# A change to a kernel

A Trainium2 kernel in raw Bass. Each change is traced through the code before it is run; then its result is given, and at the end why.

## The inputs

From the reference program:

~~~python
D_MODEL = 1024
BATCH = 1
SEQ = 1024
DEPTH = 1
ML_H = 4
ML_HD = D_MODEL // 8
ML_W = ML_H * ML_HD
ML_CONV = 4
ML_CHUNK = 64
ATT_H = 8
ATT_KV = 2
ATT_HD = 64
ATT_W = ATT_H * ATT_HD
WINDOW = 128
ATT_BLOCK = WINDOW
ROPE_THETA = 10000.0
MIX_W = ML_W + ATT_W
IN_COLS = 4 * ML_W + 2 * ML_H + ATT_W + 2 * ATT_KV * ATT_HD
D_FF = 2816
FFN_CONV = 3
N_MOD = 6
RMS_EPS = 1e-6
HEAD_DIM = 64
N_Q_HEADS = 8
N_KV_HEADS = 2
Q_PER_KV = N_Q_HEADS // N_KV_HEADS
ATTN_WIDTH = N_Q_HEADS * HEAD_DIM
KV_WIDTH = N_KV_HEADS * HEAD_DIM
ROPE_PAIRS = HEAD_DIM // 4
Q_BLOCK = 128
POOL_WINDOWS = (2, 4, 8, 16)
N_POOL_GROUPS = len(POOL_WINDOWS)
POOL_WIDTH = D_MODEL - ATTN_WIDTH
POOL_GROUP_DIM = POOL_WIDTH // N_POOL_GROUPS
MIX_WIDTH = ATTN_WIDTH + POOL_WIDTH
IN_WIDTH = ATTN_WIDTH + 2 * KV_WIDTH + POOL_WIDTH
D_FF_2 = ((8 * D_MODEL // 3 + 255) // 256) * 256
GRID_W = 64
EPS = 1e-6
_drawn_inputs = setup_inputs
def setup_inputs(seed=0):
    out = dict(first_inputs(seed))
    for name, value in second_inputs(seed + 1).items():
        if name != "x":
            out[name + "_2"] = value
    return out
def setup_inputs(seed=0):
    import zlib
    import numpy as np
    out = dict(_drawn_inputs(seed))
    spreads = {}
    factors = {'pre_mix_g': 3.751,
     'ml_conv_b': 8.0,
     'ml_i_b': 200.0,
     'ml_norm_g': 7.46,
     'attn_sinks': 8.0,
     'attn_norm_g': 4.042,
     'post_mix_g': 3.787,
     'pre_ffn_g': 2.773,
     'ffn_conv_b': 6.994,
     'post_ffn_g': 3.962,
     'norm1_g_2': 2.774,
     'q_norm_g_2': 8.0,
     'k_norm_g_2': 8.0,
     'pool_b_2': 6.442,
     'pool_scale_2': 3.127,
     'norm2_g_2': 7.709}
    for name, (base, spread) in spreads.items():
        noise = np.random.default_rng([zlib.crc32(name.encode()), seed]).standard_normal(out[name].shape)
        drawn = base * np.exp(spread * noise) if base else spread * noise
        out[name] = __import__('jax').numpy.asarray(drawn.astype(out[name].dtype))
    for name, factor in factors.items():
        out[name] = (out[name] * factor).astype(out[name].dtype)
    return out
~~~

## The kernel

This version passes the check below. Parts that the changes do not touch are left out, as marked.

~~~python
import math
from contextlib import ExitStack
import concourse.bass as bass
from concourse import mybir
F32 = mybir.dt.float32
F32R = mybir.dt.float32r
ALU = mybir.AluOpType
ACT = mybir.ActivationFunctionType
AX = mybir.AxisListType
P = 128
D = 1024
T = 1024
DK = D // P
NB = T // P
# ... lines 15 to 17 left out
ML_H = 4
ML_W = ML_H * P
GATE_COL = 4 * ML_W
# ... lines 21 to 27 left out
N_IN = 22
# ... lines 29 to 48 left out
class At:
    def __init__(self, off, i=None, per=0):
        self.off, self.i, self.per = off, i, per
    def __add__(self, k):
        return At(self.off + k, self.i, self.per)
    def val(self, mul=1, add=0):
        return self.off * mul + add if self.i is None else self.i * (self.per * mul) + (self.off * mul + add)
    def half(self, mul=1, add=0):
        return At(self.off // 2, self.i, self.per // 2).val(mul, add)
# ... lines 58 to 69 left out
        self.eng, self.sem, self.n, self.box = eng, sem, start[0], start
# ... lines 71 to 74 left out
    def wait(self, back=0):
# ... lines 76 to 80 left out
def block_kernel(nc, a, out):
    ctx = ExitStack()
    with ctx:
# ... lines 84 to 86 left out
        def sem(name):
            if name not in sems:
                sems[name] = cleared.pop() if cleared else ctx.enter_context(nc.semaphore(name))
            return sems[name]
# ... lines 91 to 115 left out
        with nc.sbuf_tensor("chunk_work", [P, DK * T], F32) as chunk_work:
            pass
        hhi = sb("hhi", [P, DK, T], F32R)
# ... lines 119 to 121 left out
        cbuf = sb("cbuf", [P, 4, T])
# ... lines 123 to 143 left out
        spill = nc.dram_tensor("spill", (P, 6, T), F32, kind="Internal").ap()
        q_parts = nc.dram_tensor("query_parts", (P, NB, 4, 2, P), F32, kind="Internal").ap()
        loaded = [sem("weights_loaded0"), sem("weights_loaded1")]
        hi_done, lo_done = sem("weights_hi"), sem("weights_lo")
        used = sem("tiles_multiplied")
        up_free = sem("up_free")
# ... lines 150 to 152 left out
        def load(sp, w, src):
# ... lines 154 to 158 left out
            sp.dma_start(dst, src).then_inc(loaded[w.off % RAW], 16)
        def split_hi(act, w):
            act.wait_ge(loaded[w.off % RAW], w.half(16, 16))
            act.wait_ge(used, w.val(add=1))
            nc.scalar.activation(whi[:, w.off % RING, :], raw[:, w.off % RAW, :], ACT.Copy).then_inc(hi_done, 1)
# ... lines 164 to 167 left out
        def split_hi_half(act, w, part, gate, n, done):
# ... lines 169 to 172 left out
            else:
                act.wait_ge(used, w.val(add=1))
# ... lines 175 to 185 left out
        def multiplied(eng, w):
            eng.wait_ge(used, w.val(add=1 + RING))
        def columns(w_dram, j, skip=0):
            return w_dram[0].rearrange("(k p) c -> p k c", p=P)[:, :, bass.ds(j.val(P, skip), P)]
        def ff_source(w, base, wg, wv, v0, wd):
# ... lines 191 to 199 left out
            if kind < 4:
                j = At(pair + kind // 2, w.i, per)
                return columns(wg, j) if kind % 2 == 0 else columns(wv, j, v0)
            return wd[0][bass.ds(At(pair + kind - 4, w.i, per).val(P), P), :]
        def tile_source(w):
# ... lines 205 to 211 stand in the diff
                return ff_source(w, T_FF, a["w_up"], a["w_up"], FF, a["w_down"])
            if o < T_OUT2:
                r = o - T_IN2
                return columns(a["w_in_2"], w + ((4 if r < 2 else 5 if r < 5 else -5 if r < 9 else -3) - T_IN2))
            if o < T_FF2:
                return columns(a["w_out_2"], w + (-T_OUT2))
            return ff_source(w, T_FF2, a["w_gate_2"], a["w_up_2"], 0, a["w_down_2"])
        def product(pe, acc, w):
# ... lines 220 to 229 left out
            mm.then_inc(used, 1)
        def half(h):
            return slice(h * HALF, (h + 1) * HALF)
        def product_by_tiles(pe, acc, w, between, passed=None):
            s = w.off % RING
            pe.wait_ge(lo_done, w.val(add=1 + RAW))
            for k in range(DK):
# ... lines 237 to 244 left out
                if k == DK - 1:
                    mm.then_inc(used, 1)
                elif passed:
                    mm.then_inc(passed, 1)
        def product_half(acc, w, h, ks=range(DK)):
# ... lines 250 to 268 left out
        def pair_products(pe, w, op_lo, u0, after_two=None):
            for t in range(2):
                pe.wait_ge(up_free, u0 + t + 1)
# ... lines 272 to 302 left out
        par_turned, par_copied, c_done = sem("params_turned"), sem("params_copied"), sem("c_turned")
# ... lines 304 to 308 left out
        ADA_FIRST = 2
# ... lines 310 to 322 left out
        LN_EXP = "natural_log_exp_and_others"
        def coef_col(c, k):
            return coef[:, 8 * c + k:8 * c + k + 1]
        class Norm:
# ... lines 327 to 337 left out
            def sp(self, sp):
                if self.park:
                    if self.y is not None:
                        sp.wait_ge(self.x_sum, DK)
                    sp.dma_start(x_park, self.src).then_inc(self.parked, 16)
# ... lines 343 to 346 left out
            def act(self, act):
# ... lines 348 to 357 left out
                for k in range(DK):
                    act.wait_ge(self.scaled, last * DK + k + 1)
                    if self.shift is None:
                        ins = nc.scalar.activation(hhi[:, k, :], cbuf[:, k % 2, :], ACT.Copy)
                    else:
                        ins = nc.scalar.activation(hhi[:, k, :], cbuf[:, k % 2, :], ACT.Identity, bias=self.shift(k))
# ... lines 364 to 373 left out
            def dve(self, dve):
                src, y, last = self.src, self.y, self.rounds - 1
# ... lines 376 to 389 left out
                for k in range(DK + 1):
# ... lines 391 to 396 left out
                    if k >= 1:
                        j = k - 1
                        dve.wait_ge(self.op_hi, j + 1)
                        if self.shift is None:
                            ins = nc.vector.tensor_tensor(hlo[:, j, :], cbuf[:, j % 2, :],
                                                          hhi[:, j, :].bitcast(F32), ALU.subtract)
                        else:
                            ins = nc.vector.scalar_tensor_tensor(
# ... lines 405 to 410 left out
        with nc.Block("setup") as block:
            @block.gpsimd
            def _(pool):
# ... lines 414 to 436 left out
            def _(sp):
# ... lines 438 to 458 left out
                for g in range(2):
                    src = a["w_in"][0].rearrange("(k p) c -> p k c", p=P)[:, :, GATE_COL + 4 * g:GATE_COL + 4 * g + 4]
# ... lines 461 to 464 left out
            def _(pe):
# ... lines 466 to 502 left out
            def _(act):
# ... lines 504 to 509 left out
                for name, k in PAR_ROWS:
                    if not name.startswith("pad"):
                        src = srcs[name] if name in srcs else a[name].rearrange("a (j p) -> (a j) p", p=P)
# ... lines 513 to 533 left out
            def _(dve):
# ... lines 535 to 562 left out
        class HalfNorm:
# ... lines 564 to 594 left out
            def columns(self, r, k, h):
                return slice(0, T) if r == 0 and k < self.full else half(h)
# ... lines 597 to 646 left out
            def dve_operands(self, dve, h, ks):
                tok, n0 = half(h), h * DK
                for k in ks:
# ... lines 650 to 657 left out
                    if k >= 1:
                        j = k - 1
                        dve.wait_ge(self.op_hi, n0 + j + 1)
                        if self.shift is None:
                            ins = nc.vector.tensor_tensor(hlo[:, j, tok], cbuf[:, j % 2, tok],
                                                          hhi[:, j, tok].bitcast(F32), ALU.subtract)
                        else:
                            ins = nc.vector.scalar_tensor_tensor(
# ... lines 666 to 668 left out
            def act_operands(self, act, h, ks):
                tok = half(h)
                for k in ks:
                    act.wait_ge(self.scaled, h * DK + k + 1)
                    if self.shift is None:
                        ins = nc.scalar.activation(hhi[:, k, tok], cbuf[:, k % 2, tok], ACT.Copy)
                    else:
                        ins = nc.scalar.activation(hhi[:, k, tok], cbuf[:, k % 2, tok], ACT.Identity, bias=self.shift(k))
                    ins.then_inc(self.op_hi, 1)
            def park(self, sp):
                for h in range(2):
                    sp.wait_ge(self.x_sum, (h + 1) * DK)
                    sp.dma_start(x_park[:, :, half(h)], self.src[:, :, half(h)]).then_inc(self.parked, 16)
            def pe_quad(self, pe, w, early=None):
# ... lines 683 to 687 left out
                for h in range(2):
                    tok = half(h)
                    for k in range(DK):
# ... lines 691 to 695 left out
                        for t in range(2):
# ... lines 697 to 701 left out
                            if h == 1 and k == DK - 1:
                                mm.then_inc(used, 1)
                    for t in (2, 3):
# ... lines 705 to 712 left out
                        if h == 1:
                            mm.then_inc(used, 1)
        qk, vt = ar(0, DK, T), ar(32, ML_H, T)
        hml = qk[:, 0:ML_H, :]
# ... lines 717 to 721 left out
        late_rows = (6 - ADA_FIRST) * DK
        LATE_FROM = 8
        row_z, row_i, row_a, row_w, row_m, row_c = (
            arena[0:ML_H, kb * 256:kb * 256 + T] for kb in (32, 36, 40, 44, 60, 64))
        col_space = gateF[:, :, :].rearrange("p a b -> p (a b)")
        cols = col_space[:, 0:P].rearrange("p (a c h) -> p a c h", a=4, h=ML_H)
        decay = col_space[:, P:P + ML_H * NB].rearrange("p (h c) -> p h c", c=NB)
        m0 = small[0:ML_H, 44:52]
        rows_dram = nc.dram_tensor("gate_rows", (ML_H, T), F32, kind="Internal").ap()
        gains_dram = nc.dram_tensor("gain_rows", (ML_H, T), F32, kind="Internal").ap()
        gains_stored = sem("gain_rows_stored")
        KEY_SCALE = math.log(float(P) ** -0.5)
        tap, conv, conv_step = sem("ml_tap"), sem("ml_conv"), sem("ml_conv_step")
        spilled = [sem(f"spilled{i}") for i in range(4)]
        tables_in, raw_copied, rotated, rope_step = (sem("rope1_" + x) for x in ("tables", "copied", "rotated", "steps"))
        query_hi, query_lo = sem("query_hi"), sem("query_lo")
        hi_stored = [sem("query_hi_stored0"), sem("query_hi_stored1")]
# ... lines 739 to 743 left out
        gate_sum, gate_row, rows_stored = sem("gate_sum"), sem("gate_rows"), sem("gate_rows_stored")
        g_dve, g_act, g_pe = sem("gates_vector"), sem("gates_scalar"), sem("gates_turned")
# ... lines 746 to 760 stand in the diff
        def tok(c):
            return slice(c * P, (c + 1) * P)
        def exponents(dve, c):
            dve.wait_ge(rows_in[c // 2], 16)
            nc.vector.tensor_tensor(row_bc[:, :, tok(c)], row_bc[:, :, tok(c)],
                                    causal[:, :].unsqueeze(1).to_broadcast([P, ML_H, P]), ALU.add).then_inc(masked, 1)
        def exponentials(act, c):
            act.wait_ge(masked, c + 1)
            for h in range(ML_H):
                ins = nc.scalar.activation(row_bc[:, h, tok(c)], row_bc[:, h, tok(c)], ACT.Exp, bias=cols[:, 0, c, h:h + 1])
            ins.then_inc(decayed, 1)
        def in_sp(sp):
# ... lines 773 to 775 left out
            for t in range(4, N_IN + 4):
                load(sp, At(t), tile_source(At(t)))
                for n in late_at(t - 2):
                    if n == 0:
                        sp.wait_ge(rope_step, 3 * len(ROPED))
                    if n >= 3:
# ... lines 782 to 788 stand in the diff
                        two = slice(c * P, (c + 2) * P)
                        sp.dma_start(row_bc[:, :, two], rows_dram[:, two].partition_broadcast(P))\
# ... lines 791 to 794 left out
        def in_pe(pe):
# ... lines 796 to 814 left out
            for t in range(2, N_IN):
                pe.wait_ge(up_free, t + 1)
# ... lines 817 to 835 left out
        def in_act(act):
            norm_mix.act(act)
            act.wait_ge(gate_loaded, 32)
            nc.scalar.activation(gateR[:, 0, :, :], gateF[:, :, :], ACT.Copy).then_inc(gate_hi, 1)
            for t in range(2):
                split_hi(act, At(t + AHEAD))
            for t in range(N_IN):
                if t >= 2:
                    split_hi(act, At(t + AHEAD))
                if 4 <= t < 8:
                    n = t - 4
                    act.wait_ge(rope_step, 3 * n + 6)
                    if n >= 2:
# ... lines 849 to 857 stand in the diff
                if kind == "qkv":
                    if t >= 4:
                        act.wait_ge(spilled[t % 4], 16)
                    nc.scalar.activation(c, acc, ACT.Copy).then_inc(up_free, 1)
                    act.wait_ge(up_free, t + 3)
                    act.sem_inc(raw_copied, 1)
                elif kind == "conv":
                    if t < 10:
                        act.wait_ge(spilled[t % 4], 48 if t >= 8 else 32)
                    elif t < 12:
                        act.wait_ge(hi_stored[t % 2], 64)
                        act.wait_ge(query_lo, 4)
                    nc.scalar.activation(c, acc, ACT.Identity, scale=conv_w(t - 6, 3),
                                         bias=par_col("ml_conv_b", t - 6)).then_inc(tap, 1)
# ... lines 872 to 882 stand in the diff
                if t == 1:
                    act.wait_ge(gate_sum, 1)
# ... lines 885 to 888 left out
                if t == 2:
                    act.wait_ge(g_dve, 4)
                    nc.scalar.activation(row_a, row_a, ACT.Exp, scale=-1.0).then_inc(g_act, 1)
                    act.wait_ge(g_act, 1)
                    nc.scalar.activation(row_a, row_a, ACT.Ln, bias=onesF[0:ML_H, 0:1]).then_inc(g_act, 1)
                if t == 5:
                    act.wait_ge(g_dve, 12)
                    nc.scalar.activation(row_w, row_w, ACT.Exp).then_inc(g_act, 1)
                    nc.scalar.activation(row_z, row_z, ACT.Exp).then_inc(g_act, 1)
                    nc.scalar.activation(row_m, row_m, ACT.Exp, scale=-1.0).then_inc(g_act, 1)
        def in_dve(dve):
            n = [0]
            def link(ins):
                ins.then_inc(g_dve, 1)
                n[0] += 1
                dve.wait_ge(g_dve, n[0])
# ... lines 905 to 916 left out
            def gates_first():
                nc.vector.memset(row_c, 1.0).then_inc(g_dve, 1)
                n[0] += 1
                dve.wait_ge(g_dve, n[0])
# ... lines 921 to 946 left out
            for t in range(N_IN):
# ... lines 948 to 957 left out
                if kind_of(t) == "conv":
                    acc, c = up[t % 2], cbuf[:, t % 4, :]
                    dve.wait_ge(tap, t - 5)
                    for d in (1, 2, 3):
                        if d > 1:
                            dve.wait_ge(conv_step, 2 * (t - 6) + d - 1)
                        nc.vector.scalar_tensor_tensor(out=c[:, d:T], in0=acc[:, 0:T - d], scalar=conv_w(t - 6, 3 - d),
                                                       in1=c[:, d:T], op0=ALU.mult, op1=ALU.add)\
                          .then_inc(up_free if d == 3 else conv_step, 1)
                if t == 7:
# ... lines 968 to 970 left out
                    nc.vector.tensor_copy(decay[:, :, :].rearrange("p h c -> p (h c)"),
                                          gates_out[:, P:P + ML_H * NB]).then_inc(g_dve, 1)
# ... lines 973 to 978 left out
                        dve.wait_ge(late_reduced, seg - 1)
                    add_ada_row(late_acc[seg % 2], late_row[m % 3], k).then_inc(late_added, 1)
# ... lines 981 to 988 stand in the diff
                    for c, gain, seg in ((1, "post_mix_g", 2), (2, "pre_ffn_g", 4), (3, "post_ffn_g", 5)):
                        gains(c, gain, seg)
        def in_pool(pool):
            for t in range(2):
# ... lines 993 to 996 left out
                pool.dma_start(spill[:, 4 + t, :], cbuf[:, t, :]).then_inc(spilled[t], 16)
            def query(n):
# ... lines 999 to 1002 left out
                store_query(pool, n, 0, hi.bitcast(F32), hi_stored[n % 2])
                pool.wait_ge(query_lo, n + 1)
                store_query(pool, n, 1, c, spilled[t % 4])
            query(0)
            pool.wait_ge(g_dve, 8)
            pool.dma_start(rows_dram, row_a).then_inc(rows_stored, 16)
            query(1)
            query(2)
# ... lines 1011 to 1019 stand in the diff
        VA = P + 1
        work_at = [0]
        def work(*shape):
            n, at = math.prod(shape), work_at[0]
# ... lines 1024 to 1033 stand in the diff
        THREE = 3 * VA
        ps_main = [up[0][:, i * HALF:i * HALF + THREE].rearrange("p (h b) -> p h b", b=VA) for i in range(2)]
# ... lines 1036 to 1038 left out
        ps_s, ps_t = heads(down[1][:, 0:512]), heads(down[1][:, 512:1024])
# ... lines 1040 to 1045 left out
            sp.dma_start(gain_rows[c % 3], gains_dram[:, c * P:(c + 1) * P].partition_broadcast(P)).then_inc(gains_in[c % 3], 16)
        qa = ar(16, 4, T)
# ... lines 1048 to 1077 stand in the diff
                if c >= 3:
                    pool.wait_ge(c_main, c - 1)
                nc.gpsimd.tensor_tensor(gained[c % 2], qk[:, 0:ML_H, tok(c)], gain_rows[c % 3], ALU.mult).then_inc(c_gained, 1)
            def values(c):
                pool.wait_ge(c_tokens, c + 1)
                if c >= 2:
                    pool.wait_ge(c_update, c - 1)
                nc.gpsimd.tensor_tensor(value_w[c % 2], value_tok[c % 2],
# ... lines 1086 to 1093 stand in the diff
            multiplied(pool, At(N_IN - 1))
            nc.gpsimd.memset(value_tok[0][:, :, P:VA], 1.0)
# ... lines 1096 to 1103 left out
            keys.pool_zeros(pool)
# ... lines 1105 to 1111 left out
        def chunk_act(act, keys):
            def tokens(c):
# ... lines 1114 to 1117 left out
                if c < NB - 1:
                    nc.scalar.activation(key_tok[c % 2], ps_k, ACT.Copy)
# ... lines 1120 to 1128 stand in the diff
                v = stats[c % 2][1]
                act.wait_ge(c_sq, c + 1)
# ... lines 1131 to 1138 stand in the diff
            for c in range(NB):
                if c + 2 < NB:
# ... lines 1141 to 1154 stand in the diff
                mm.then_inc(c_turned, 1)
            def update(c):
# ... lines 1157 to 1161 left out
                for h in range(ML_H):
                    mm = nc.tensor.matmul(update_of(h), key_tok[c % 2][:, h, :], value_w[c % 2][:, h, :],
                                          start=True, stop=True)
                mm.then_inc(c_update, 1)
            def outputs(c):
                pe.wait_ge(c_weights, c + 1)
# ... lines 1168 to 1175 left out
                for h in range(ML_H):
                    mm = nc.tensor.matmul(main_of(c, h), weights_[c % 2][:, h, :], value_tok[c % 2][:, h, :],
# ... lines 1178 to 1182 left out
            def turn_back(c):
                pe.wait_ge(c_scaled, c + 1)
                if c:
                    pe.wait_ge(c_done, c)
                for h in range(ML_H):
                    mm = nc.tensor.transpose(ps_t[:, h, :], scaled[c % 2][:, h, :], identF[:, :])
                mm.then_inc(c_out, 1)
# ... lines 1190 to 1196 stand in the diff
            update(0)
            for c in range(NB):
# ... lines 1199 to 1205 left out
            pe.wait_ge(kv_in[1], 16)
            keys.pe(pe)
            turn_back(NB - 2)
            return lambda: turn_back(NB - 1)
        def chunk_dve(dve, keys):
            def weigh(c):
# ... lines 1212 to 1215 left out
                nc.vector.tensor_tensor(weights_[c % 2], row_bc[:, :, tok(c)], ps_s, ALU.mult).then_inc(c_weights, 1)
# ... lines 1217 to 1219 left out
            def new_state(c):
                old, new = state[c % 2], state[(c + 1) % 2]
                dve.wait_ge(c_update, c + 1)
                if c == 0:
                    nc.vector.tensor_copy(new[:, 0:3, :], ps_update)
                    ins = nc.vector.tensor_copy(new[:, 3, :], ps_last_update)
                else:
                    dve.wait_ge(c_state, c)
                    for h in range(ML_H):
                        ins = nc.vector.scalar_tensor_tensor(out=new[:, h, :], in0=old[:, h, :],
                                                             scalar=decay[:, h, c:c + 1], in1=update_of(h),
                                                             op0=ALU.mult, op1=ALU.add)
                ins.then_inc(c_state, 1)
            def denominators(c):
                r, low = stats[c % 2][0], cols[:, 3, c, :]
                parts = ((slice(0, 3), ps_main[c % 2][:, :, P]), (slice(3, 4), last_head[c % 2][:, P:VA]))
                dve.wait_ge(c_last, c + 1)
                for hs, d in parts:
                    nc.vector.tensor_tensor(r[:, hs], d, low[:, hs], ALU.max).then_inc(c_den, 1)
                for i, (hs, d) in enumerate(parts):
                    dve.wait_ge(c_den, 5 * c + i + 1)
                    nc.vector.scalar_tensor_tensor(out=r[:, hs], in0=d, scalar=-1.0, in1=r[:, hs], op0=ALU.mult,
                                                   op1=ALU.max).then_inc(c_den, 1)
                dve.wait_ge(c_den, 5 * c + 4)
                nc.vector.reciprocal(r, r).then_inc(c_den, 1)
            def scale(c):
                r, v = stats[c % 2]
                dve.wait_ge(c_rstd, c + 1)
                if c >= 2:
                    dve.wait_ge(c_out, c - 1)
                nc.vector.tensor_tensor(v, v, r, ALU.mult).then_inc(c_scaled_by, 1)
                dve.wait_ge(c_scaled_by, c + 1)
                nc.vector.tensor_tensor(scaled[c % 2][:, 0:3, :], ps_main[c % 2][:, :, 0:P],
                                        v[:, 0:3].unsqueeze(2).to_broadcast([P, 3, P]), ALU.mult)
                nc.vector.tensor_scalar(scaled[c % 2][:, 3, :], last_head[c % 2][:, 0:P], v[:, 3:4], None, ALU.mult)\
                  .then_inc(c_scaled, 1)
# ... lines 1256 to 1262 stand in the diff
            weigh(1)
            for c in range(NB):
# ... lines 1265 to 1279 stand in the diff
        cos_t, sin_t = ar(40, T), ar(44, T)
        gflat = gateR[:, :, :, :].rearrange("p i a b -> p (i a b)")
        hflat, lflat = hhi[:, :, :].rearrange("p k t -> p (k t)"), hlo[:, :, :].rearrange("p k t -> p (k t)")
        def attention(name, full, stage, ka, va):
# ... lines 1284 to 1286 left out
            ptile = ML_H * P
# ... lines 1288 to 1312 left out
            S = {x: sem(f"{name}_{x}") for x in names}
            sink_neg, sink_pos = down[1][:, HALF:HALF + 8], down[1][:, HALF + 8:HALF + 16]
            class Keys:
                def act_key(self, act, g, r):
                    nc.scalar.activation(khh[64 * r:64 * r + 64, g, pad:kn], ka[64 * g:64 * g + 64, :],
                                         ACT.Copy).then_inc(S["keys"], 1)
# ... lines 1319 to 1323 left out
                def act_values(self, act):
                    act.wait_ge(S["vturned"], 1)
                    nc.scalar.activation(vall[:, pad // P:, :, 64:128], self.turned(), ACT.Copy).then_inc(S["vhi"], 1)
# ... lines 1327 to 1329 left out
                def pool_key(self, pool, g):
                    pool.wait_ge(S["keys"], 2 * g + 2)
# ... lines 1332 to 1338 left out
                def dve_keys(self, dve, g):
                    dve.wait_ge(S["keys"], 2 * g + 2)
                    nc.vector.tensor_tensor(klo[0:64, g, pad:kn], ka[64 * g:64 * g + 64, :],
                                            khh[64 * g:64 * g + 64, g, pad:kn].bitcast(F32), ALU.subtract).then_inc(S["klo"], 1)
# ... lines 1343 to 1350 left out
            lead = stage(Keys())
            ps_t = down[0]
            ps_o = [down[1][:, 0:512], down[1][:, 512:1024] if full else down[1][:, 0:512]]
            def query_blocks(eng, ahead, body):
                ahead()
                body(At(0), True)
                with eng.Fori(0, 3) as i:
                    body(At(1, i, 2), True)
                    body(At(2, i, 2), True)
                body(At(7), False)
# ... lines 1361 to 1397 left out
            q_in = [[sem(f"{name}_queries{j}_{b}") for b in range(2)] for j in range(parts)]
            first_block = At(0)
            with nc.Block(name) as block:
                @block.sync
                def _(sp):
                    def fetch(n):
                        q = qsts[n.off % 2].rearrange("p j s t -> p (j s t)").bitcast(F32)
                        w = 1024 // parts
                        src = q_parts[:, bass.ds(n.val(), 1), :, :, :].rearrange("p n j s t -> p (n j s t)")
                        ge(sp, S["scores"], unit(n, 0), -per_n)
                        if n.off == 1:
                            sp.wait_ge(S["scores"], 1)
                        for j in range(parts):
                            if full and n.off == 0 and n.i is None:
                                lead.sp_query(sp, j)
                            sp.dma_start(q[:, j * w:(j + 1) * w], src[:, j * w:(j + 1) * w]).then_inc(q_in[j][n.off % 2], 16)
# ... lines 1414 to 1421 stand in the diff
                        n, e = norm(n, e)
                        u, sl = unit(n, e), e % 2
                        act.wait_ge(S["neg_max"], u.val(add=1))
                        ge(act, S["turned"], At(2 * u.off, u.i, 2 * u.per), -2)
                        if full:
                            nc.scalar.activation(prob[sl], up[sl][:, :], ACT.Exp, scale=SC, bias=st[:, sl, 4:5],
                                                 accum_out=st[:, sl, 8:9]).then_inc(S["exp"], 1)
                        else:
                            for r in range(4):
                                nc.scalar.activation(prob[sl][:, r * wk:(r + 1) * wk], up[sl][:, r * wk:(r + 1) * wk],
                                                     ACT.Exp, scale=SC, bias=st[:, sl, 4 + r:5 + r],
# ... lines 1433 to 1435 left out
                    def ahead():
                        lead.act(act)
                        exponentials(At(0), 0)
                    def body(n, more):
                        for e in range(per_n):
# ... lines 1441 to 1447 left out
                            for h in range(2):
                                act.wait_ge(S["turned"], u.val(2, h + 1))
                                nc.scalar.activation(half_of(pths[(e // units) % 2], e, h), half_src(h),
                                                     ACT.Copy).then_inc(S["p_hi"], 1)
# ... lines 1452 to 1460 left out
                    def take_out(n, gr, g):
                        act.wait_ge(S["pv"], gr.val(add=1))
                        for half in range(2):
                            o_ = ps_o[side(gr)][0:64, :].rearrange("p (j s t) -> p j s t", s=2, t=P)[:, :, half, :]
                            ins = nc.scalar.activation(qa[64 * half:64 * half + 64, 2 * g:2 * g + 2, tokens(n)], o_,
                                                       ACT.Copy)
                        ins.then_inc(S["out"], 1)
                    def copy_out(gr):
                        act.wait_ge(S["pv"], gr.val(add=1))
                        ge(act, S["out"], gr)
                        nc.scalar.activation(otmp[0:64, :], ps_o[side(gr)][64:128, :], ACT.Copy).then_inc(S["out_copy"], 1)
                    query_blocks(act, ahead, body)
                @block.gpsimd
                def _(pool):
# ... lines 1475 to 1483 left out
                    def body(n, more):
# ... lines 1485 to 1499 left out
                def _(pe):
                    def scores(n, e, first=False):
# ... lines 1502 to 1514 left out
                        else:
                            mask = 0 if n.off == 0 and n.i is None else 1
                            keys = bass.ds(n.val(P), 2 * P)
# ... lines 1518 to 1529 left out
                    def turn(n, e):
                        u, sl = unit(n, e), e % 2
                        pe.wait_ge(S["scaled"], u.val(add=1))
                        for h in range(2):
                            ge(pe, S["p_lo"], At(2 * u.off + h, u.i, 2 * u.per), -1)
                            for k in range(4):
                                src = prob[sl][:, (4 * h + k) * P:(4 * h + k + 1) * P] if full else \
# ... lines 1537 to 1573 left out
                    def body(n, more):
# ... lines 1575 to 1593 left out
                def _(dve):
# ... lines 1595 to 1628 left out
                    def outputs(n, gr, g):
                        dve.wait_ge(S["out_copy"], gr.val(add=1))
                        for half in range(2):
                            o_ = ps_o[side(gr)][0:64, :].rearrange("p (j s t) -> p j s t", s=2, t=P)[:, :, half, :]
                            t_ = otmp[0:64, :].rearrange("p (j s t) -> p j s t", s=2, t=P)[:, :, half, :]
                            ins = nc.vector.tensor_tensor(qa[64 * half:64 * half + 64, 2 * g:2 * g + 2, tokens(n)],
                                                          o_, t_, ALU.add)
                        ins.then_inc(S["out"], 1)
# ... lines 1637 to 1646 left out
                    def body(n, more):
                        for e in range(per_n):
                            if full and n.off == 0 and n.i is None:
                                lead.dve_unit(dve, e)
# ... lines 1651 to 1660 left out
                    query_blocks(dve, ahead, body)
        lasting = ("weights_loaded0", "weights_loaded1", "weights_hi", "weights_lo", "tiles_multiplied", "up_free",
                   "dve_step", "spilled0", "spilled1", "spilled2", "spilled3", "gate_rows_stored", "gain_rows_stored",
                   "query_hi_stored0", "query_hi_stored1")
        used_up = [n for n in sems if n not in lasting]
# ... lines 1666 to 1674 stand in the diff
                self.keys.act_values(act)
                act.wait_ge(c_done, NB)
                for i in range(2):
                    act.wait_ge(spilled[i], 64)
            def pool(self, pool):
                in_pool(pool)
                chunk_pool(pool, self.keys)
                pool.wait_ge(c_done, NB)
            def pe(self, pe):
                in_pe(pe)
                self.last_turn = chunk_pe(pe, self.keys)
# ... lines 1686 to 1688 left out
            def dve(self, dve):
                in_dve(dve)
                chunk_dve(dve, self.keys)
                dve.wait_ge(c_done, NB)
            def dve_second(self, dve):
                self.keys.dve_values(dve)
        attention("attn", False, FirstLead, cbuf[:, 2, :], cbuf[:, 3, :])
        class Mix:
# ... lines 1697 to 1703 left out
            def act(self, act):
                def hi(j):
                    nc.scalar.activation(hhi[:, j, :], self.tile(j), ACT.Copy).then_inc(self.op_hi, 1)
# ... lines 1707 to 1709 left out
                for j in range(4):
                    nc.scalar.activation(cbuf[:, j, :], self.tile(4 + j), ACT.Square).then_inc(self.squared, 1)
# ... lines 1712 to 1716 left out
                nc.scalar.activation(r, down[1][:, :], ACT.Ln, bias=eps, scale=1.0 / 512).then_inc(self.log_done, 1)
                act.wait_ge(self.log_done, 1)
                nc.scalar.activation(r, r, ACT.Exp, scale=-0.5).then_inc(self.rstd_done, 1)
# ... lines 1720 to 1753 left out
            def sp(self, sp):
                sp.wait_ge(self.lead.op_lo, DK)
                sp.dma_start(xt, x_park).then_inc(self.back, 16)
                for t in range(4, DK + 4):
                    load(sp, At(self.base + t), tile_source(At(self.base + t)))
# ... lines 1759 to 1855 left out
        def feed_forward(name, base, y, conv_gelu, lead, norm, tail=None, next_w=None, finish=None):
# ... lines 1857 to 1903 left out
            def sp_program(sp):
                def fetch(w):
                    load(sp, w, tile_source(w))
# ... lines 1907 to 2289 left out
        class Pooling:
# ... lines 2291 to 2294 left out
            def sp(self, sp):
                sp.dma_start(edge_t, a["edge"]).then_inc(self.loaded, 16)
                sp.dma_start(pool_wt, a["pool_w_2"][0].rearrange("g c d -> c g d")).then_inc(self.loaded, 16)
# ... lines 2298 to 2343 left out
            def act(self, act, g):
                act.wait_ge(self.product_done, g + 1)
                nc.scalar.activation(pool_u[:, g, :], down[g % 2][:, :], ACT.Identity, bias=coef[:, 32 + g:33 + g],
                                     scale=par_col("pool_scale_2", g)).then_inc(self.biased, 1)
# ... lines 2348 to 2364 left out
            def sp(self, sp):
                ffn1.sp(sp)
                sp.wait_ge(used, T_IN2 + RING)
                pooling.sp(sp)
                sp.dma_start(cos_t, a["rope"][:, 2, :]).then_inc(tables, 16)
                sp.dma_start(sin_t, a["rope"][:, 3, :]).then_inc(tables, 16)
                for t in range(4, N_IN2 + 4):
                    load(sp, At(t + T_IN2), tile_source(At(t + T_IN2)))
                    if t >= 11:
                        self.store(sp, t - 11)
# ... lines 2375 to 2671 left out
            def sp(self, sp):
                for b in range(NB):
                    sp.wait_ge(self.copied, b + 1)
                    if b >= NB // 2:
                        sp.wait_ge(self.other, b - NB // 2 + 1)
                    sp.dma_start(out_v[b], rows[:, b, :]).then_inc(self.stored, 16)
                sp.wait_ge(self.stored, 16 * NB)
        ffn2 = feed_forward("ffn2", T_FF2, xt, False, out2, norm2_2, finish=Output())
        with nc.Block("ffn2") as block:
            @block.sync
            def _(sp):
                ffn2.sp(sp)
            @block.tensor
            def _(pe):
                ffn2.pe(pe)
            @block.scalar
            def _(act):
                ffn2.act(act)
            @block.vector
            def _(dve):
                ffn2.dve(dve)
            @block.gpsimd
            def _(pool):
# ... lines 2695 to 2731 left out
~~~

## The check

Each version is built for the chip and then run in the instruction-level simulator with its race detector on. The run must end, and the outputs must be finite and agree with the reference within bounds. A version can fail by a data race, a semaphore race, a deadlock, NaN or inf, wrong values, a read of memory that it has not written, or a refusal by the build. The simulator fills memory that was never written with NaN and refuses most reads of bytes that still belong to an earlier tile.

## Change 1, to the kernel above

~~~diff
--- before.py
+++ after.py
@@ -205,7 +205,8 @@
             o = w.off
             if o < T_OUT:
                 r = o - T_IN
-                return columns(a["w_in"], w + (20 if r < 2 else 14 if r < 6 else -6), 8 if r < 6 else 0)
+                shift = 20 if r < 2 else 14 if r < 6 else -6 if r < 14 else -2 if r < 18 else -10
+                return columns(a["w_in"], w + shift, 8 if r < 6 else 0)
             if o < T_FF:
                 return columns(a["w_out"], w + (-T_OUT))
             if o < T_IN2:
@@ -746,15 +747,16 @@
         gates_out = down[1]
         ROPED = (0, 2, 3, 4, 5)
         def kind_of(t):
-            return "qkv" if t < 6 else "conv" if t < 14 else "v" if t < 18 else "o"
+            return "qkv" if t < 6 else "conv" if t < 14 else "o" if t < 18 else "v"
         def chunks(row):
             return row.rearrange("h (c t) -> h c t", t=P)
         def conv_w(j, tapno):
             return par[:, PAR["ml_conv_w"] + 8 * tapno + j:PAR["ml_conv_w"] + 8 * tapno + j + 1]
         def late_at(t):
-            return range(max(0, 3 * (t - LATE_FROM)), max(0, min(late_rows, 3 * (t - LATE_FROM + 1))))
+            return range(max(0, 4 * (t - LATE_FROM)), max(0, min(late_rows, 4 * (t - LATE_FROM + 1))))
         def late_closed(t):
             return [n // DK for n in late_at(t) if n % DK == DK - 1]
+        EXP_FROM = 18
         row_bc = ar(48, ML_H, T)
         rows_in = [sem(f"chunk_rows{i}") for i in range(NB // 2)]
         masked, decayed = sem("chunk_exponents"), sem("chunk_exponentials")
@@ -782,7 +784,7 @@
                         sp.wait_ge(late_added, n - 2)
                     sp.dma_start(late_row[n % 3], ada_rows(ADA_FIRST + n // DK, n % DK))\
                       .then_inc(late_loaded[n % 3], 16)
-                if t == N_IN + 2:
+                if t == N_IN - 1:
                     sp.wait_ge(rows_stored, 16)
                     sp.wait_ge(late_reduced, 6 - ADA_FIRST)
                     for c in range(0, NB, 2):
@@ -849,9 +851,11 @@
                         act.wait_ge(hi_stored[n % 2], 32)
                         act.wait_ge(query_lo, n - 1)
                     nc.scalar.activation(query_hi_of[n % 2], cbuf[:, (t - 2) % 4, :], ACT.Copy).then_inc(query_hi, 1)
-                if t >= N_IN - 2:
-                    act.wait_ge(g_dve, 13)
-                    for c in range(4 * (t - N_IN + 2), 4 * (t - N_IN + 3)):
+                if t in (EXP_FROM + 1, EXP_FROM + 2):
+                    if t == EXP_FROM + 1:
+                        nc.scalar.preload_act_table_set(LN_EXP)
+                        act.wait_ge(g_dve, 13)
+                    for c in range(4 * (t - EXP_FROM - 1), 4 * (t - EXP_FROM)):
                         exponentials(act, c)
                 multiplied(act, At(t))
                 c, acc, kind = cbuf[:, t % 4, :], up[t % 2][:, :], kind_of(t)
@@ -872,11 +876,11 @@
                     act.wait_ge(up_free, t + 3)
                     nc.scalar.activation(qk[:, t - 6, :], c, ACT.Silu).then_inc(conv, 1)
                 elif kind == "v":
-                    if t == 14:
+                    if t == 18:
                         act.wait_ge(rows_stored, 16)
                         act.wait_ge(gains_stored, 16)
                         act.wait_ge(g_pe, 1)
-                    nc.scalar.activation(vt[:, t - 14, :], acc, ACT.Copy).then_inc(up_free, 1)
+                    nc.scalar.activation(vt[:, t - 18, :], acc, ACT.Copy).then_inc(up_free, 1)
                 else:
                     act.wait_ge(conv, 8)
                     nc.scalar.activation(c, acc, ACT.Sigmoid).then_inc(up_free, 1)
@@ -981,8 +985,8 @@
                 for seg in late_closed(t - 2):
                     dve.wait_ge(late_reduced, seg + 1)
                     modulate(ADA_FIRST + seg, down[1][:, seg * DK:(seg + 1) * DK]).then_inc(late_done, 1)
-                if t == N_IN - 2:
-                    for c in range(NB):
+                if t in (EXP_FROM, EXP_FROM + 1):
+                    for c in range(4 * (t - EXP_FROM), 4 * (t - EXP_FROM + 1)):
                         exponents(dve, c)
                 if t == N_IN - 1:
                     dve.wait_ge(late_done, 6 - ADA_FIRST)
@@ -1011,9 +1015,9 @@
             pool.wait_ge(g_act, 4)
             pool.dma_start(gains_dram, row_w).then_inc(gains_stored, 16)
             query(3)
-            for t in range(18, N_IN):
+            for t in range(14, 18):
                 pool.wait_ge(up_free, t + 3)
-                pool.dma_start(spill[:, t - 18, :], cbuf[:, t % 4, :]).then_inc(spilled[t % 4], 16)
+                pool.dma_start(spill[:, t - 14, :], cbuf[:, t % 4, :]).then_inc(spilled[t % 4], 16)
         n_up[0] += N_IN
         def heads(v, width=P):
             return v.rearrange("p (h t) -> p h t", t=width)
@@ -1024,10 +1028,10 @@
             work_at[0] += n
             v = chunk_work[:, at:at + n]
             return v.rearrange("p (a b) -> p a b", b=shape[1]) if len(shape) == 2 else v
-        weights_, key_tok, gate_tok, scaled = ([work(ML_H, P) for _ in range(2)] for _ in range(4))
+        weights_, key_tok, scaled = ([work(ML_H, P) for _ in range(2)] for _ in range(3))
+        gate_tok = [work(ML_H, P) for _ in range(3)]
         value_tok, value_w, state = ([work(ML_H, VA) for _ in range(2)] for _ in range(3))
         last_head = [work(VA) for _ in range(2)]
-        squares_c = work(ML_H, P)
         stats = [[work(ML_H) for _ in range(2)] for _ in range(2)]
         gained = [lead_work[:, 6912 + 512 * i:7424 + 512 * i].rearrange("p (h t) -> p h t", t=P) for i in range(2)]
         gain_rows = [ar(64 + 2 * i, ML_H, P) for i in range(3)]
@@ -1048,30 +1052,32 @@
         ka, va = ar(32, T), ar(36, T)
         kvq = ar(16, 6, T)
         c_scaled_by = sem("chunk_scale")
-        gate_in, kv_in = [sem("chunk_gates0"), sem("chunk_gates1")], [sem("chunk_key_in"), sem("chunk_value_in")]
+        gate_in, kv_in = [sem(f"chunk_gates{i}") for i in range(3)], [sem("chunk_key_in"), sem("chunk_value_in")]
         c_turned, c_tokens, c_weights, c_values, c_gain = (
             sem("chunk_" + x) for x in ("turned", "tokens", "weights", "values", "gains"))
         c_main, c_update, c_out = (sem("chunk_" + x) for x in ("outputs", "update", "out_turned"))
         c_state, c_zero, c_last, c_den, c_sq, c_log, c_rstd, c_scaled, c_done, c_gained = (
             sem("chunk_" + x) for x in ("state", "ones", "last_head", "den", "squares", "logs", "rstd", "scaled",
                                         "done", "gained"))
-        def chunk_sp(sp):
+        def chunk_sp(sp, first_query):
             for i in (2, 3):
                 sp.wait_ge(spilled[i], 48)
                 sp.dma_start(cbuf[:, i, :], spill[:, i + 2, :]).then_inc(kv_in[i - 2], 16)
             for i in range(2):
                 sp.wait_ge(spilled[i], 64)
             sp.wait_ge(used, N_IN)
-            for b in range(2):
+            for b in range(3):
                 sp.dma_start(gate_tok[b], spill[:, 0:4, tok(b)]).then_inc(gate_in[b], 16)
+            for i in range(2):
+                sp.wait_ge(hi_stored[i], 64)
+            first_query()
             for c in range(2, NB):
                 if c + 2 < NB:
                     sp.wait_ge(c_gained, c - 1)
                     gain_load(sp, c + 2)
-                sp.wait_ge(c_done, c - 1)
-                sp.dma_start(gate_tok[c % 2], spill[:, 0:4, tok(c)]).then_inc(gate_in[c % 2], 16)
-            for i in range(2):
-                sp.wait_ge(hi_stored[i], 64)
+                if c >= 3:
+                    sp.wait_ge(c_done, c - 2)
+                    sp.dma_start(gate_tok[c % 3], spill[:, 0:4, tok(c)]).then_inc(gate_in[c % 3], 16)
         def chunk_pool(pool, keys):
             def gained_queries(c):
                 pool.wait_ge(gains_in[c % 3], 16 * ((c - 1) // 3 + 1))
@@ -1086,8 +1092,8 @@
                                         cols[:, 1, c, :].unsqueeze(2).to_broadcast([P, ML_H, VA]),
                                         ALU.mult).then_inc(c_values, 1)
             def gains_of(c):
-                pool.wait_ge(gate_in[c % 2], 16 * (c // 2 + 1))
-                nc.gpsimd.tensor_tensor(gate_tok[c % 2], gate_tok[c % 2],
+                pool.wait_ge(gate_in[c % 3], 16 * (c // 3 + 1))
+                nc.gpsimd.tensor_tensor(gate_tok[c % 3], gate_tok[c % 3],
                                         par_col("ml_norm_g", 0, 4).unsqueeze(2).to_broadcast([P, ML_H, P]),
                                         ALU.mult).then_inc(c_gain, 1)
             pool.wait_ge(g_dve, 13)
@@ -1120,9 +1126,10 @@
                 nc.scalar.activation(value_tok[c % 2][:, :, 0:P], ps_v, ACT.Copy).then_inc(c_tokens, 1)
             def squares_of(c):
                 act.wait_ge(c_den, 5 * c + 5)
+                act.wait_ge(c_weights, c + 1)
                 for h in range(ML_H):
                     src = main_of(c, h)[:, 0:P] if h < 3 else last_head[c % 2][:, 0:P]
-                    ins = nc.scalar.activation(squares_c[:, h, :], src, ACT.Square,
+                    ins = nc.scalar.activation(row_bc[:, h, tok(c)], src, ACT.Square,
                                                scale=stats[c % 2][0][:, h:h + 1], accum_out=stats[c % 2][1][:, h:h + 1])
                 ins.then_inc(c_sq, 1)
             def rstd(c):
@@ -1131,8 +1138,6 @@
                 nc.scalar.activation(v, v, ACT.Ln, bias=eps, scale=1.0 / P).then_inc(c_log, 1)
                 act.wait_ge(c_log, c + 1)
                 nc.scalar.activation(v, v, ACT.Exp, scale=-0.5).then_inc(c_rstd, 1)
-            nc.scalar.preload_act_table_set(LN_EXP)
-            act.wait_ge(g_dve, 13)
             tokens(0)
             tokens(1)
             act.wait_ge(kv_in[0], 16)
@@ -1141,14 +1146,16 @@
                     tokens(c + 2)
                 squares_of(c)
                 rstd(c)
-                if 2 <= c < 6:
-                    keys.act_key(act, (c - 2) // 2, c % 2)
+                if c < 4:
+                    keys.act_key(act, c // 2, c % 2)
         def chunk_pe(pe, keys):
             def turn(c):
                 if c:
                     pe.wait_ge(c_tokens, c)
                     pe.wait_ge(c_weights, c)
                 for h in range(ML_H):
+                    if c == 0:
+                        pe.wait_ge(up_free, N_IN - 1 + h)
                     nc.tensor.transpose(ps_k[:, h, :], qk[:, 4 + h, tok(c)], identF[:, :])
                     nc.tensor.transpose(ps_v[:, h, :], vt[:, h, tok(c)], identF[:, :])
                     mm = nc.tensor.matmul(ps_s[:, h, :], qk[:, 4 + h, tok(c)], qk[:, h, tok(c)], start=True, stop=True)
@@ -1190,7 +1197,6 @@
             pe.wait_ge(conv, 8)
             pe.wait_ge(late_done, 6 - ADA_FIRST)
             pe.wait_ge(g_dve, 13)
-            pe.wait_ge(up_free, N_IN)
             turn(0)
             turn(1)
             pe.wait_ge(up_free, N_IN + 2)
@@ -1256,7 +1262,7 @@
             def gated(c):
                 dve.wait_ge(c_out, c + 1)
                 dve.wait_ge(c_gain, c + 1)
-                nc.vector.tensor_tensor(hml[:, :, tok(c)], ps_t, gate_tok[c % 2], ALU.mult).then_inc(c_done, 1)
+                nc.vector.tensor_tensor(hml[:, :, tok(c)], ps_t, gate_tok[c % 3], ALU.mult).then_inc(c_done, 1)
             multiplied(dve, At(N_IN - 1))
             keys.dve_pads(dve)
             weigh(0)
@@ -1265,15 +1271,18 @@
                 last_of(c)
                 if c + 1 < NB:
                     new_state(c)
-                denominators(c)
+                    if c:
+                        scale(c - 1)
+                    denominators(c)
+                else:
+                    denominators(c)
+                    scale(c - 1)
                 if c >= 2:
                     gated(c - 2)
-                if c:
-                    scale(c - 1)
                 if c + 2 < NB:
                     weigh(c + 2)
-                else:
-                    keys.dve_keys(dve, c + 2 - NB)
+                if c in (3, 5):
+                    keys.dve_keys(dve, (c - 3) // 2)
             scale(NB - 1)
             gated(NB - 2)
             gated(NB - 1)
@@ -1414,8 +1423,12 @@
                     def body(n, more):
                         if more:
                             fetch(n + 1)
-                    lead.sp(sp)
-                    query_blocks(sp, lambda: fetch(At(0)), body)
+                    if full:
+                        lead.sp(sp)
+                        query_blocks(sp, lambda: fetch(first_block), body)
+                    else:
+                        lead.sp(sp, lambda: fetch(first_block))
+                        query_blocks(sp, lambda: None, body)
                 @block.scalar
                 def _(act):
                     def exponentials(n, e):
@@ -1666,9 +1679,9 @@
         class FirstLead:
             def __init__(self, keys):
                 self.keys = keys
-            def sp(self, sp):
+            def sp(self, sp, first_query):
                 in_sp(sp)
-                chunk_sp(sp)
+                chunk_sp(sp, first_query)
             def act(self, act):
                 in_act(act)
                 chunk_act(act, self.keys)
~~~

### Trace

1. Diff in order:
 - `tile_source`: w_in column shifts for tiles 14..21.
 - `kind_of`: "o" is now 14..17, "v" 18..21.
 - `late_at`: 4 rows per tile instead of 3; `EXP_FROM = 18`.
 - `in_sp`: the `row_bc` loads move from t=24 to t=21.
 - `in_act`, `in_dve`: exponentials at t=19,20 and exponents at t=18,19. The table preload moves with them.
 - `in_act`: v goes to `vt[:, t-18]`.
 - `in_pool`: gate spills for t=14..17.
 - Work space: `gate_tok` has three slots, `squares_c` is gone, `gate_in` has three semaphores.
 - `chunk_sp`: three early gate loads, early first query, ring of 3.
 - `squares_of`: scratch is now `row_bc`.
 - `act_key` at c<4; `turn(0)` waits on `up_free` per head.
 - `chunk_dve`: `scale(c-1)` is placed before `denominators(c)`, except at the last chunk; `dve_keys` at c=3,5.
 - Attention `sp` and `FirstLead.sp` take a `first_query` callback.

2. Columns. Tile 0 uses shift 20 and skip 8: 2568 = 2056 + 512, the key columns, so T_IN is 0. Before, r=14..17 gave columns 8..11 (v) and r=18..21 gave 12..15 (o). After, 14-2=12 through 15 is o, and 18-10=8 through 11 is v. This matches `kind_of`.

3. Late rows. `late_rows` is 32, so t=8..15 takes four rows each. Segments close at t=9, 11, 13, 15 and are modulated at t=11..17. Could SP block? At SP iteration t, row n=4(t-10)+3 waits `late_added` n-2, made by DVE in iteration t-2, whose weight tile is already loaded. No cycle.

4. o at t=14 writes `cbuf[:, 2, :]`. Its earlier user is conv tile 10, and `act.wait_ge(conv, 8)` follows every conv tile's Silu, including tile 13, which waited `up_free` 16. That also keeps ACT's increments for 14 from standing in for DVE's for 13. Pool waits `up_free` t+3 = 17..20, in ACT order. The slots t%4 are 2,3,0,1, as they were for 18..21, so the `spilled` totals of 48 and 64 are unchanged.

5. Row broadcasts. `row_bc` is kb 48..63, and `row_m` sits at kb 60. SP at t=21 waits `rows_stored` and `late_reduced` 4; the late rows end at t=15, well after the gate work of t=5..7. DVE at t=18 waits `rows_in`. Does that lock? SP reaches t=21 once tile 19 is split; the splits run two tiles ahead, so this belongs to iteration 17 on ACT. The DVE split lines are left out. No cycle appears in the printed lines. ACT at t=19 waits `masked` 1..4, made by DVE at t=18.

6. v writes kb 32..47, over `row_z`, `row_i`, `row_a`, `row_w`. At t=18 the waits `rows_stored`, `gains_stored` and `g_pe` precede it. The move is later than before, so it is closed.

7. Space. Before: 8*512 + 6*516 + 2*129 + 512 + 16 = 7978 floats. After: 6*512 + 3*512 + 3096 + 258 + 16 = 7978, below 8192.

8. The `chunk_work` tensor is opened and closed just before `hhi = sb("hhi", [P, DK, T], F32R)`, both of 8192 4-byte elements per partition, so the work space lies on `hhi`. `gate_tok` begins after weights, keys and scaled, at 3*2*512 = 3072, and ends at 4608: `hhi` planes k=3 and k=4. The PE reads those planes in every input product through tile 21. What keeps SP's gate loads behind tile 21?

9. SP's waits there are `spilled[i]` 48 and 64, then `sp.wait_ge(used, N_IN)`, i.e. 22. What does `used` 22 mean? `multiplied` is `eng.wait_ge(used, w.val(add=1 + RING))`, and ACT uses it before it reads tile t's accumulator, so finishing tile w brings `used` to w+1+RING. `split_hi` waits `w.val(add=1)` to reuse the slot of w-RING, the same offset. The later `sp.wait_ge(used, T_IN2 + RING)` agrees. Tile 21 done is therefore 22+RING, and a value of 22 shows only tile 21-RING.

10. RING's own line is left out. `pe_quad` bounds it: within h=0 tiles t=0,1 and then (2, 3) are multiplied, while `used` rises only at h == 1. Four tiles are held together, so RING is at least 4, and `used` 22 shows at most tile 17.

11. Before the change, the `spilled` waits covered the gap: `spilled[1]` 64 came from the spill of o tile 21, after its Sigmoid, hence after its product. Now `spilled[1]` 64 comes from tile 17. That implicit order is gone.

12. Does SP's own program order replace it? `in_sp` ends with the load of tile 25. Raw slots alternate by w%2, so that load needs tile 23's split. ACT issues `split_hi(act, At(t + AHEAD))` near the top of iteration 21, before `multiplied(act, At(21))`. With AHEAD 2 (four tiles loaded ahead, two raw slots), it follows the evacuation of tile 20 and waits `used` 24, tile 19 at most. `load`'s waits (154 to 158) and DVE's part (948 to 957) are left out; the printed ones show nothing past tile 20. The two `kv_in` loads add no product wait.

13. Other users of this space do guard it: pool has `multiplied(pool, At(N_IN - 1))`, DVE has `multiplied(dve, At(N_IN - 1))`, and ACT passes iteration 21. Only SP lacks it. `gate_tok[0..2]` can be written by DMA while the PE streams `hhi` k=3,4 for v tile 21. The Trainium skill's SBUF page says DMA and engines have separate ports, so no hardware arbitration orders these accesses.

14. Rest, briefly. Gate ring: slot c%3 is reloaded after `c_done` c-2, which is chunk c-3 gated; c=3 waits 1, c=7 waits 5. `gate_in` counts are 16*(c//3+1), correct for c=0,3,6. `squares_of` waits `c_weights` c+1, so `weigh(c)` has read that `row_bc` slice. `turn(0)` head h waits `up_free` 21+h, which is tile 18+h evacuated. `scale(c-1)` needs `c_rstd` c, and ACT reaches it after `c_den` 5(c-1)+5, already issued. The early query's destination aliasing is left out of the listing.

15. Weighing: the gate loads are unordered with tile 21's reads of `hhi`, a gap opened by moving o before v. It needs no rare schedule, since SP is free about when PE runs tile 21. The remaining doubt is a hidden wait in `load` or around it. The forecast is a data race on `hhi`/`gate_tok`, with spoiled v values as its consequence.

Verdict before the run: it fails with a data race (chance of passing: 17 in 100).

### Result

The version failed with a data race.

~~~text
RaceCondition: Single-core race (core 0)
WRITE(chunk_work) without proper synchronization with prior op READ(hhi) which is PE instruction #1246, but this WRITE is only synchronized with PE instructions through #1234. The current op is SDMA packets on HWDGE queue of SP (qSPDynamicHW) engines 0,1,2,3,4,5,6,7,8,9,10,11,12,13,14,15 (#98 on engine 0).
Prior Instruction I-2709 :  PE Matmult out=[dt.float32@ps1_set:[[1024, 128], [1, 512]]] in=[dt.float32r@hhi_set+3072:[[8192, 128], [1, 512]], dt.float32r@wlo_set+1408:[[4096, 128], [1, 128]]] start_tensor_calc=False stop_tensor_calc=False tile_size=(128, 128) tile_position=(0, 0) 
Current Instruction I-591 :  SP DMACopy wait:S[tiles_multiplied]>=22 out=[dt.float32@chunk_work_set+3072:[[8192, 128], [128, 4], [1, 128]]] in=[dt.float32@spill_set:[[6144, 128], [1024, 4], [1, 128]]] queue=qSPDynamicHW mode=Copy oob_is_err=True cce_op=AluOpType.bypass single_packet=False ant_dge_precooked=True  update:S[chunk_gates0]+=16
~~~

## Trying a fix

Steps 8 to 11 found this. The SP write's `tiles_multiplied>=22` orders PE only through #1234; #1246 still reads `hhi` at 3072, where `gate_tok[0]` starts. The repair must wait for tile 21's product, `used` 22+RING. SP alone lacks that wait.

~~~diff
--- before.py
+++ after.py
@@ -1066,5 +1066,5 @@
             for i in range(2):
                 sp.wait_ge(spilled[i], 64)
-            sp.wait_ge(used, N_IN)
+            multiplied(sp, At(N_IN - 1))
             for b in range(3):
                 sp.dma_start(gate_tok[b], spill[:, 0:4, tok(b)]).then_inc(gate_in[b], 16)
~~~

`multiplied(sp, At(N_IN - 1))` holds all three gate loads and the first query load behind the last read of `hhi`. Tile 21's product needs none of them, and SP has already issued its weights, so no cycle arises. The work space stays at 7978 floats. The main remaining risk is the early query load, whose destination stands in left-out lines, followed by the earlier key copies and the reordered `scale`; the first fault could have hidden any of these. Chance of passing: 80 in 100.

The patched version passed the check.

The run confirms that the race is gone and that no second fault stood behind it in the simulator; the patched version was not run on a chip. The patch cures the fault. It gives up the overlap of the three gate loads and the first query load with the end of tile 21's product. "orders PE only through #1234" credits the printed wait, but the message does not say which wait supplied that number.

## Why change 1 failed

The rule is the check's own: a write needs an order after an earlier read of the same bytes, so the waits in front of SP's write have to prove the last product, by `used` or by another semaphore. The row of 4096 in the message's `wlo` operand makes RING 4, so `used` proves it at 26. Before the change the same `used` line stood there, but `spilled[1]` 64 came from o tile 21's spill, issued after its Sigmoid. A chip could be harmed: by the Trainium skill's SBUF page, DMA and engine ports are separate, so `hhi` could change under the product.

The trace in hindsight. The forecast was right. Steps 8 to 11 decided it, and they hold. Step 10's bound "at least 4" is exactly 4. Step 12 guessed at "AHEAD 2" and rested on left-out waits in `load` and the DVE part; the message settles that none of them reaches the last product's read. Step 3's DVE timing, step 5's freedom from a cycle and step 14's early-query destination also rested on unprinted lines. The patched version keeps all of these and passed, so the simulator accepts them.

To carry over. When tiles of a pipeline are reordered, recompute what each semaphore value after it proves, the counter's starting offset included, before a DMA or an engine reuses the operand buffer. Here a spill's semaphore had covered the last product only while that tile came last.
